# A change to a kernel

A Trainium2 kernel in Tile for eight cores. Each change is traced through the code before it is run; then its result is given, and at the end why.

## The inputs

From the reference program:

~~~python
D_MODEL = 1024
BATCH = 1
SEQ = 512
DEPTH = 2
BLOCK = 128
EPS = 1e-6
NEG = -1e30
MLA_HEADS = 8
MLA_Q_RANK = 256
MLA_KV_RANK = 128
MLA_NOPE = 64
MLA_ROPE = 32
MLA_V = 64
MLA_WIDTH = MLA_HEADS * MLA_V
ROPE_THETA = 10000.0
SWA_HEADS = 8
SWA_KV_HEADS = 2
SWA_GROUP = SWA_HEADS // SWA_KV_HEADS
SWA_HEAD_DIM = 64
SWA_WINDOW = 128
SWA_WIDTH = SWA_HEADS * SWA_HEAD_DIM
SWA_KV_WIDTH = SWA_KV_HEADS * SWA_HEAD_DIM
DIFF_HEADS = 4
DIFF_HEAD_DIM = 64
DIFF_WIDTH = DIFF_HEADS * 2 * DIFF_HEAD_DIM
REL_BUCKETS = 32
REL_MAX_DIST = 128
REL_HEADS = SWA_HEADS + DIFF_HEADS
N_BRANCH = 3
IN_SPLITS = (MLA_Q_RANK, MLA_KV_RANK, MLA_ROPE, MLA_WIDTH,
             SWA_WIDTH, SWA_KV_WIDTH, SWA_KV_WIDTH, SWA_WIDTH,
             DIFF_WIDTH, DIFF_WIDTH, DIFF_WIDTH, DIFF_WIDTH,
             N_BRANCH * D_MODEL)
IN_COLS = sum(IN_SPLITS)
kernel_name = "hybrid_mla_swa_diff_encoder"
_drawn_inputs = setup_float32
def setup_float32(seed: int = 0) -> dict:
    key = jax.random.key(0)
    ks = jax.random.split(key, 24)
    D, L = D_MODEL, DEPTH
    nrm = jax.random.normal
    f32 = jnp.float32
    return {
        "x": nrm(ks[0], (BATCH, SEQ, D), f32),
        "c": nrm(ks[1], (BATCH, D), f32),
        "w_ada": nrm(ks[2], (L, D, 3 * D), f32) * (0.5 * D ** -0.5),
        "b_ada": nrm(ks[3], (L, 3 * D), f32) * 0.01,
        "g_pre": 1.0 + 0.1 * nrm(ks[4], (L, D), f32),
        "g_post": 1.0 + 0.1 * nrm(ks[5], (L, D), f32),
        "w_in": nrm(ks[6], (L, D, IN_COLS), f32) * D ** -0.5,
        "g_q": 1.0 + 0.1 * nrm(ks[7], (L, MLA_Q_RANK), f32),
        "w_uq": nrm(ks[8], (L, MLA_Q_RANK, MLA_HEADS * (MLA_NOPE + MLA_ROPE)), f32) * MLA_Q_RANK ** -0.5,
        "g_kv": 1.0 + 0.1 * nrm(ks[9], (L, MLA_KV_RANK), f32),
        "w_ukv": nrm(ks[10], (L, MLA_KV_RANK, MLA_HEADS * (MLA_NOPE + MLA_V)), f32) * MLA_KV_RANK ** -0.5,
        "sink": nrm(ks[11], (L, SWA_HEADS), f32) * 0.5,
        "lam_q1": nrm(ks[12], (L, DIFF_HEAD_DIM), f32) * 0.1,
        "lam_k1": nrm(ks[13], (L, DIFF_HEAD_DIM), f32) * 0.1,
        "lam_q2": nrm(ks[14], (L, DIFF_HEAD_DIM), f32) * 0.1,
        "lam_k2": nrm(ks[15], (L, DIFF_HEAD_DIM), f32) * 0.1,
        "g_sub": 1.0 + 0.1 * nrm(ks[16], (L, 2 * DIFF_HEAD_DIM), f32),
        "w_o_mla": nrm(ks[17], (L, MLA_WIDTH, D), f32) * MLA_WIDTH ** -0.5,
        "w_o_swa": nrm(ks[18], (L, SWA_WIDTH, D), f32) * SWA_WIDTH ** -0.5,
        "w_o_diff": nrm(ks[19], (L, DIFF_WIDTH, D), f32) * DIFF_WIDTH ** -0.5,
        "w_out": nrm(ks[20], (L, D, D), f32) * D ** -0.5,
        "rel_bias": nrm(ks[21], (REL_BUCKETS, REL_HEADS), f32) * 0.5,
    }
def setup_float32(seed=0):
    import zlib
    import numpy as np
    out = dict(_drawn_inputs(seed))
    spreads = {}
    factors = {'b_ada': 3.018,
     'g_q': 8.0,
     'g_kv': 3.418,
     'sink': 32.763,
     'lam_q1': 3.156,
     'lam_k2': 13.18,
     'lam_q2': 2.846,
     'g_sub': 3.778,
     'rel_bias': 3.085}
    for name, (base, spread) in spreads.items():
        noise = np.random.default_rng([zlib.crc32(name.encode()), seed]).standard_normal(out[name].shape)
        drawn = base * np.exp(spread * noise) if base else spread * noise
        out[name] = __import__('jax').numpy.asarray(drawn.astype(out[name].dtype))
    for name, factor in factors.items():
        out[name] = (out[name] * factor).astype(out[name].dtype)
    return out
def setup_inputs():
    return {k: jnp.asarray(v).astype(jnp.bfloat16) for k, v in setup_float32(0).items()}
~~~

## The kernel

This version passes the check below. Parts that the changes do not touch are left out, as marked.

~~~python
import math
from contextlib import ExitStack
import ml_dtypes
import numpy as np
import concourse.bass as bass
from concourse import mybir
BF = mybir.dt.bfloat16
F32 = mybir.dt.float32
ACT = mybir.ActivationFunctionType
ALU = mybir.AluOpType
AX = mybir.AxisListType
D = 1024
S = 512
L = 2
EPS = 1e-6
# ... lines 16 to 18 left out
O_KB = 1440
O_ZB = 1696
O_QC = 2208
# ... lines 22 to 24 left out
O_G = 4256
GROUP = [list(range(8))]
# ... lines 27 to 46 left out
def _consts():
    bf = ml_dtypes.bfloat16
    ident = np.eye(128, dtype=np.float32).astype(bf)
    p = np.arange(128)
    pair = (p[:, None] % 64 == p[None, :] % 64).astype(np.float32)
# ... lines 52 to 65 left out
    sel = np.zeros((2, 128, 128), np.float32)
# ... lines 67 to 69 left out
def kernel(tc, ins, outs):
# ... lines 71 to 74 left out
    d_pair = nc.inline_tensor(c_pair, name="c_pair")
    d_tab = nc.inline_tensor(c_tab, name="c_tab")
    d_krtab = nc.inline_tensor(c_krtab, name="c_krtab")
# ... lines 78 to 80 left out
    pid = nc.sync.partition_id()
    half = pid % 2
    kvg = pid // 4
    dh = pid // 2
    pidv = nc.vector.partition_id()
    halfv = pidv % 2
    with ExitStack() as es:
        es.enter_context(tc.manual_schedule())
        wp = es.enter_context(tc.sbuf_pool(name="wp", bufs=1))
        tp = es.enter_context(tc.sbuf_pool(name="tp", bufs=1))
        ps_sc = es.enter_context(tc.psum_pool(name="ps_sc", bufs=2))
        ps_pj = es.enter_context(tc.psum_pool(name="ps_pj", bufs=2))
        ps_sm = es.enter_context(tc.psum_pool(name="ps_sm", bufs=2))
        def sc_tile():
            return ps_sc.tile([128, 2, 512], F32, name="sc")
        def pj_tile(shape=(128, 512)):
# ... lines 97 to 107 stand in the diff
        def wd(out, in_, depth=3):
            i = sd(out=out, in_=in_)
            if len(issued) >= depth:
# ... lines 111 to 121 stand in the diff
        for h in range(2):
# ... lines 123 to 130 stand in the diff
            f(out=t[:], in_=ins["w_ada"][l].rearrange("(p k) c -> p k c", k=8))
            wada[l] = t
        load_ada(0, sd)
        stg = wp.tile([88, 128], BF, name="stg")
        r0 = 0
        for n, m in (("b_ada", 24), ("g_pre", 8), ("g_post", 8), ("g_q", 2), ("g_kv", 1), ("g_sub", 1)):
# ... lines 137 to 165 stand in the diff
            wd(wo[0:64], ins["w_o_mla"][l].rearrange("(r p) c -> p r c", p=64))
            wd(wo[64:128], ins["w_o_swa"][l].rearrange("(r p) c -> p r c", p=64))
            wdf = wp.tile([128, 4, 128], BF, name=f"wod{l}", tag="wod")
            wd(wdf[:], ins["w_o_diff"][l].rearrange("(r p) c -> p r c", p=128))
            wt = wp.tile([128, 8, 1024], BF, name=f"wout{l}", tag="wout")
            s = ins["w_out"][l].rearrange("(k p) c -> p k c", p=128)
            for q in range(4):
                wd(wt[:, 2 * q:2 * q + 2, :], s[:, 2 * q:2 * q + 2, :])
            w["woms"], w["wod"], w["wout"] = wo, wdf, wt
        onehot = wp.tile([33, 2, 1024], BF, name="onehot")
        tabc = wp.tile([33, 2], BF, name="tabc")
# ... lines 177 to 184 stand in the diff
        A.activation(out=th[:], in_=cT[:], func=ACT.Tanh, scale=0.5)
        V.tensor_scalar(out=th[:], in0=th[:], scalar1=0.5, scalar2=0.5, op0=ALU.mult, op1=ALU.add)
        cact = wp.tile([128, 8], BF, name="c_act")
        V.tensor_tensor(out=cact[:], in0=th[:], in1=cT[:], op=ALU.mult)
        mhalf = wp.tile([128, 2], F32, name="mhalf")
        V.memset(mhalf[:], -0.5)
        def rsqrt(dst, ssq):
            pe = tp.tile([128, 1], F32, name="pe1", bufs=2)
            V.tensor_scalar(out=pe[:], in0=ssq, scalar1=EPS, scalar2=None, op0=ALU.add)
            P.tensor_tensor(out=dst, in0=pe[:], in1=mhalf[:, 0:1], op=ALU.pow)
# ... lines 195 to 202 left out
        def token_norm_T(xf):
            junk = tp.tile([128, 512], BF, name="junk")
            ssq = tp.tile([128, 1], F32, name="ssq", bufs=2)
            A.activation(out=junk[:], in_=xf[:], func=ACT.Square, scale=1.0 / 32, accum_out=ssq[:])
            r = pair_rsqrt(ssq)
            xr = tp.tile([128, 512], BF, name="xr")
            V.tensor_scalar(out=xr[:], in0=xf[:], scalar1=r[:], scalar2=None, op0=ALU.mult)
            pt = sm_tile([128, 4, 128], BF)
# ... lines 211 to 223 stand in the diff
            ps = sm_tile([128, 4], F32)
# ... lines 225 to 235 stand in the diff
            MOD[l] = (av, md)
        def gate_rows(l):
            av, md = MOD[l]
            gg = wp.tile([128, 8], BF, name=f"gg{l}")
            V.scalar_tensor_tensor(out=gg[:], in0=md[:, 16:24], scalar=0.25, in1=st[:, 64 + 8 * l:72 + 8 * l], op0=ALU.mult, op1=ALU.mult)
            ps = pj_tile()
            for k in range(8):
                h, j = divmod(k, 4)
                mm(ps[64 * h:64 * h + 64, 128 * j:128 * j + 128], lhsT=gg[:, k:k + 1].broadcast_to([128, 64]), rhs=ident[:], start=True, stop=True)
# ... lines 245 to 262 stand in the diff
            V.tensor_copy(tabb[:], tabc[:].unsqueeze(2).broadcast_to([33, 2, 128]))
            for v in range(2):
                for c in range(2):
                    ps = pj_tile()
# ... lines 267 to 276 left out
            rd(BS[:], 1, 383, 384)
        pst = sm_tile([128, 88], BF)
        T.transpose(pst[:], stg[:], ident[0:88, 0:88])
# ... lines 280 to 293 stand in the diff
        ropet = wp.tile([128, 512], F32, name="ropet")
        lt = wp.tile([1, 4, 128], BF, name="lamt")
        skt = wp.tile([1, 2], BF, name="skt")
# ... lines 297 to 306 left out
        def params():
# ... lines 308 to 321 left out
            for l in range(L):
# ... lines 323 to 327 left out
                for j in range(2):
                    g = st[:, 80 + 2 * l + j:81 + 2 * l + j]
                    for d0, d1, s0 in ((0, 96, 0), (96, 112, 80), (112, 128, 64)):
                        P.tensor_scalar(out=uqs[:, j, d0:d1], in0=wuq[:, l, j, s0:s0 + d1 - d0], scalar1=g, scalar2=None, op0=ALU.mult)
                ukvs = wp.tile([128, 128], BF, name=f"wukvs{l}")
                P.tensor_scalar(out=ukvs[:], in0=wukv[:, l, :], scalar1=st[:, 84 + l:85 + l], scalar2=None, op0=ALU.mult)
                W[l]["uq"], W[l]["ukv"] = uqs, ukvs
# ... lines 335 to 347 stand in the diff
                sq = tp.tile([128, 1], F32, name="lr_sq")
                jk = tp.tile([128, 256], BF, name="lr_jk")
                A.activation(out=jk[0:64, :], in_=ps[0:64, 0:256], func=ACT.Square, scale=1.0 / 16, accum_out=sq[0:64, :])
                A.activation(out=jk[64:128, 0:128], in_=ps[64:128, 0:128], func=ACT.Square, scale=math.sqrt(1.0 / 128), accum_out=sq[64:128, :])
                rr = tp.tile([128, 1], F32, name="lr_r")
                rsqrt(rr[:], sq[:])
# ... lines 354 to 394 stand in the diff
            def diff_scores(i):
                sc = sc_tile()
# ... lines 397 to 407 stand in the diff
                rd = tp.tile([128, 2], F32, name="rdd", bufs=2)
                V.reciprocal(rd[:], den[:, i, :])
                rl = tp.tile([128, 1], F32, name="rld", bufs=2)
                V.tensor_tensor(out=rl[:], in0=rd[:, 1:2], in1=w["nlam"], op=ALU.mult)
                A.activation(out=SB[:, i, 1, :], in_=SB[:, i, 1, :], func=ACT.Copy, scale=rl[:])
                a = tp.tile([128, 512], BF, name="ad", bufs=2)
                V.scalar_tensor_tensor(out=a[:], in0=SB[:, i, 0, :], scalar=rd[:, 0:1], in1=SB[:, i, 1, :], op0=ALU.mult, op1=ALU.add)
                return a
            def diff_T(i, a):
                pt = sm_tile([128, 4, 128], BF)
                for kt in range(4):
                    T.transpose(pt[:, kt, :], a[:, 128 * kt:128 * kt + 128], ident[:])
# ... lines 420 to 468 stand in the diff
            qTm = tp.tile([96, 512], BF, name="qTm")
# ... lines 470 to 489 stand in the diff
                for h in range(2):
                    b = 2 * h + u
                    lo, hi, o = band(b)
                    r = slice(64 * h, 64 * h + 64)
                    mm(sc[:, h, 0:128 * (hi - lo)], lhsT=q2[r, 128 * u:128 * u + 128], rhs=kT2[r, 128 * lo:128 * hi], start=True, stop=True)
                for h in range(2):
                    b = 2 * h + u
                    lo, hi, o = band(b)
# ... lines 498 to 556 stand in the diff
                    lo, hi, o = band(b)
                    for kt in range(lo, hi):
                        T.transpose(pt[:, n, :], pts[:, b, 128 * (kt - lo):128 * (kt - lo) + 128], ident[:])
# ... lines 560 to 596 stand in the diff
                mm(pc[:], lhsT=w["wod"][:, h, :], rhs=odG[:, 2 * h:2 * h + 2, :], start=(h == 0), stop=(h == 3))
# ... lines 598 to 610 stand in the diff
                    mm(pab[h][:, 0, 0:256], lhsT=w["woms"][0:64, r, :], rhs=oG[0:64, r, q], start=(r == 0), stop=(r == 7))
                    mm(pab[h][:, 1, 0:256], lhsT=w["woms"][64:128, r, :], rhs=oG[64:128, r, q], start=(r == 0), stop=(r == 7))
                V.scalar_tensor_tensor(out=ma[:, q], in0=gt[:, 0, q], scalar=1.0, in1=pab[h][:, 0, 0:256], op0=ALU.add, op1=ALU.mult)
# ... lines 614 to 621 stand in the diff
                    mm(py[64 * h:64 * h + 64, :], lhsT=mG[:, k, :], rhs=w["wout"][:, k, 512 * h:512 * h + 512], start=(k == 0), stop=(k == 7))
# ... lines 623 to 647 stand in the diff
        for k in range(8):
            h, j = divmod(k, 4)
            src = pt[:, j, 64 * h:64 * h + 64]
# ... lines 651 to 661 stand in the diff
~~~

## The check

Each version is built for the chip and then run in the instruction-level simulator with its race detector on. The run must end, and the outputs must be finite and agree with the reference within bounds. A version can fail by a data race, a semaphore race, a deadlock, NaN or inf, wrong values, a read of memory that it has not written, or a refusal by the build. The simulator fills memory that was never written with NaN and refuses most reads of bytes that still belong to an earlier tile. Tile gives a tile its slot at its first write; tiles of one tag take their slots in the order in which the code first writes them, while other ready work may be reordered; a deadlock over slots is found when the kernel is built. The race detector takes semaphore waits and drains, with what follows from them, as order. Queue order serves between TensorE's matmuls and transposes, except in the row-tile case below; on another engine it does not order a compute instruction's write after an earlier compute instruction's read, whatever the distance. It also counts as data races, when nothing orders them, two engines on one PSUM bank and 32-partition quadrant, reads included; two matmuls from different row tiles of one tiling mode into one bank and quadrant; and two Pool instructions in which different Q7 cores both read or both write the same 16 partitions, the cores being counted from each operand's start partition. A wait on an engine's compute instruction covers its earlier compute instructions. Most reads of SBUF or PSUM bytes last written under another tensor's name are refused, padding included.

## Change 1, to the kernel above

~~~diff
--- before.py
+++ after.py
@@ -97,11 +97,22 @@
             return ps_pj.tile(list(shape), F32, name="pj")
         def sm_tile(shape, dt):
             return ps_sm.tile(shape, dt, name="sm")
-        def gather(dst, src, pattern, kind="repeat"):
-            with tc.collective(replica_groups=GROUP, shared_outs=[dst], sems=1) as cc:
-                (recv,) = cc.sems
-                inc = cc.remote_dma_broadcast_einops(dst, src, remote_sem=recv, **{kind: pattern})
-                cc.wait_inc(recv, inc, acquire=[dst])
+        class Exchanges:
+            def __init__(self, dsts):
+                self.es = ExitStack()
+                self.cc = self.es.enter_context(tc.collective(replica_groups=GROUP, shared_outs=dsts, sems=len(dsts)))
+                self.left = list(self.cc.sems)
+            def send(self, dst, src, pattern, kind="repeat"):
+                sem = self.left.pop(0)
+                inc = self.cc.remote_dma_broadcast_einops(dst, src, remote_sem=sem, **{kind: pattern})
+                self.cc.wait_inc(sem, inc, acquire=[dst])
+            def close(self):
+                self.es.close()
+        T = nc.tensor
+        V = nc.vector
+        A = nc.scalar
+        P = nc.gpsimd
+        mm = T.matmul
         sd = nc.sync.dma_start
         sync_dep = mybir.DependencyInfo(mybir.DependencyClass.Sync, mybir.DependencyReason.DATA)
         issued = []
@@ -111,11 +122,8 @@
                 tc.add_manual_dep(i.ins, issued[-depth].ins.name, sync_dep, reason="pace")
             issued.append(i)
             return i
-        T = nc.tensor
-        V = nc.vector
-        A = nc.scalar
-        P = nc.gpsimd
-        mm = T.matmul
+        def hold(i, after):
+            tc.add_manual_dep(i.ins, after.ins.name, sync_dep, reason="pace")
         cT = wp.tile([128, 8], BF, name="cT")
         A.dma_start(out=cT[:], in_=ins["c"][0, :].rearrange("(p k) -> p k", p=128))
         x_bf = wp.tile([128, 512], BF, name="x_bf")
@@ -123,8 +131,13 @@
             sd(out=x_bf[64 * h:64 * h + 64, :], in_=ins["x"][0, :, 512 * h:512 * h + 512])
         ident = wp.tile([128, 128], BF, name="ident")
         A.dma_start(out=ident[:], in_=d_ident[:, :])
+        warm = wp.tile([1, 2], F32, name="warm")
+        V.memset(warm[:], 0.0)
+        A.activation(out=warm[:], in_=warm[:], func=ACT.Exp)
         pair = wp.tile([128, 128], F32, name="pair")
-        A.dma_start(out=pair[:], in_=d_pair[:, :])
+        for h in range(2):
+            r = slice(64 * h, 64 * h + 64)
+            V.tensor_copy(pair[r, :].rearrange("p (a b) -> p a b", a=2), ident[r, r].unsqueeze(1).broadcast_to([64, 2, 64]))
         wada = [None, None]
         def load_ada(l, f):
             t = wp.tile([128, 8, 384], BF, name=f"wada{l}", tag="wada")
@@ -137,29 +150,34 @@
             sd(out=stg[r0:r0 + 2 * m, :], in_=ins[n].rearrange("l (j p) -> (l j) p", p=128))
             r0 += 2 * m
         W = [dict() for _ in range(L)]
-        def win(l, name, offs, n, extra=None):
+        def win(l, name, offs, n, after=None):
             t = wp.tile([128, 8, n * len(offs) if isinstance(offs, list) else n], BF, name=f"w{name}{l}", tag="wg" if name == "g" else f"w{name}{l}")
             src = ins["w_in"][l]
             for i, off in enumerate(offs if isinstance(offs, list) else [offs]):
-                wd(t[:, :, n * i:n * i + n], src[:, bass.ds(off, n)].rearrange("(k p) c -> p k c", p=128))
+                d = wd(t[:, :, n * i:n * i + n], src[:, bass.ds(off, n)].rearrange("(k p) c -> p k c", p=128))
+                if after is not None:
+                    hold(d, after)
             W[l][name] = t
-        def load_lr(l):
+        def load_lr1(l):
             t = wp.tile([128, 8, 672], BF, name=f"wlr{l}")
-            src = ins["w_in"][l]
-            wd(t[:, :, 0:416], src[:, 0:416].rearrange("(k p) c -> p k c", p=128))
-            wd(t[:, :, 416:672], src[:, O_KB:O_KB + 256].rearrange("(k p) c -> p k c", p=128))
+            wd(t[:, :, 0:416], ins["w_in"][l][:, 0:416].rearrange("(k p) c -> p k c", p=128))
             W[l]["lr"] = t
+        def load_lr2(l, after=None):
+            i = wd(W[l]["lr"][:, :, 416:672], ins["w_in"][l][:, O_KB:O_KB + 256].rearrange("(k p) c -> p k c", p=128))
+            if after is not None:
+                hold(i, after)
         def load_a(l):
             win(l, "kc", O_KC + dh * 128, 128)
-            load_lr(l)
+            load_lr1(l)
+            load_lr2(l)
             win(l, "qc", O_QC + dh * 128, 128)
             win(l, "vc", O_VC + dh * 128, 128)
         def load_b(l):
             win(l, "z", [O_ZA + pid * 64, O_ZB + pid * 64], 64)
             win(l, "qb", O_QB + pid * 64, 64)
             win(l, "zc", O_ZC + dh * 128, 128)
-        def load_g(l):
-            win(l, "g", [O_G + b * 1024 + pid * 128 for b in range(3)], 128)
+        def load_g(l, after=None):
+            win(l, "g", [O_G + b * 1024 + pid * 128 for b in range(3)], 128, after)
         def load_o(l):
             w = W[l]
             wo = wp.tile([128, 8, 128], BF, name=f"woms{l}", tag="woms")
@@ -177,8 +195,10 @@
         V.memset(tabc[:], NEG)
         onesb = wp.tile([1, 128], F32, name="onesb")
         V.memset(onesb[:], 1.0)
-        mm4 = wp.tile([128, L, 4], F32, name="modm")
-        V.memset(mm4[:], 0.0)
+        xs = wp.tile([128, 520], BF, name="xs")
+        V.memset(xs[:, 512:520], 0.0)
+        mm1 = wp.tile([128, 4], F32, name="mm1")
+        V.memset(mm1[:], 0.0)
         lrb = wp.tile([128, 512], BF, name="lrb")
         V.memset(lrb[:], 0.0)
         th = wp.tile([128, 8], F32, name="c_th")
@@ -211,13 +231,23 @@
             for j in range(4):
                 T.transpose(pt[:, j, :], xr[:, 128 * j:128 * j + 128], ident[:])
             return pt
+        xrG = wp.tile([128, 8, 520], BF, name="xrG", tag="t8a")
+        mg1 = wp.tile([128, 8, 4], F32, name="mg1")
+        hT1 = wp.tile([128, 2, 8, 4, 64], BF, name="hT1")
+        def dests(l):
+            lrG = wp.tile([128, 8, 6, 64], BF, name=f"lrG{l}", tag="lrG")
+            odG = wp.tile([128, 8, 256], BF, name=f"odG{l}", tag="odG")
+            oG = wp.tile([128, 8, 512], BF, name=f"oG{l}", tag="oG")
+            mG = wp.tile([128, 8, 64], BF, name=f"mG{l}", tag="mG")
+            return lrG, odG, oG, mG
+        def opened(l, before, after):
+            t = dests(l)
+            lrG, odG, oG, mG = t
+            return t, Exchanges(before[:1] + [lrG[:]] + before[1:] + [odG[:], oG[64:128], oG[0:64], mG[:]] + after)
+        dst0, xc0 = opened(0, [xrG[:], mg1[:]], [hT1[:, 0], hT1[:, 1]])
         pt0 = token_norm_T(x_bf)
-        xrT = wp.tile([128, 8, 64], BF, name="xrT")
         for h in range(2):
-            V.tensor_copy(xrT[:, 4 * h:4 * h + 4, :], pt0[:, :, 64 * h:64 * h + 64])
-        xrG = wp.tile([128, 8, 8, 64], BF, name="xrG", tag="t8a")
-        gather(xrG[:].rearrange("p r k t -> p r (k t)"), xrT[:].rearrange("p k t -> p (k t)"), "R p f -> S p R f")
-        mg = wp.tile([128, L, 8, 4], F32, name="modg")
+            V.tensor_copy(xs[:, 256 * h:256 * h + 256].rearrange("p (j t) -> p j t", j=4), pt0[:, :, 64 * h:64 * h + 64])
         st = wp.tile([128, 88], F32, name="stT")
         MOD = [None, None]
         def ada(l):
@@ -225,11 +255,17 @@
             for j in range(3):
                 for k in range(8):
                     mm(ps[:, j:j + 1], lhsT=wada[l][:, k, 128 * j:128 * j + 128], rhs=cact[:, k:k + 1], start=(k == 0), stop=(k == 7))
-            V.tensor_copy(mm4[:, l, 0:3], ps[:, 0:3])
-            gather(mg[:, l], mm4[:, l, :], "R p f -> S p R f")
+            if l == 0:
+                last = V.tensor_copy(xs[:, 512:520].bitcast(F32)[:, 0:3], ps[:, 0:3])
+                xc0.send(xrG[:], xs[:], "R p f -> S p R f")
+            else:
+                last = V.tensor_copy(mm1[:, 0:3], ps[:, 0:3])
+                xc0.send(mg1[:], mm1[:], "R p f -> S p R f")
+            return last
         def mod(l):
             md = wp.tile([128, 24], F32, name=f"mod{l}")
-            V.tensor_tensor(out=md[:].rearrange("p (r j) -> p r j", j=3), in0=mg[:, l, :, 0:3],
+            src = xrG[:, :, 512:520].bitcast(F32) if l == 0 else mg1[:]
+            V.tensor_tensor(out=md[:].rearrange("p (r j) -> p r j", j=3), in0=src[:, :, 0:3],
                             in1=st[:, 24 * l:24 * l + 24].rearrange("p (r j) -> p r j", j=3), op=ALU.add)
             av = wp.tile([128, 8], F32, name=f"av{l}")
             V.scalar_tensor_tensor(out=av[:], in0=md[:, 8:16], scalar=1.0, in1=st[:, 48 + 8 * l:56 + 8 * l], op0=ALU.add, op1=ALU.mult)
@@ -245,18 +281,19 @@
             G = wp.tile([128, 512], F32, name=f"G{l}")
             A.copy(G[:], ps[:])
             W[l]["G"] = G
-        ada(0)
         win(0, "kc", O_KC + dh * 128, 128)
-        load_lr(0)
+        load_lr1(0)
+        last = ada(0)
+        load_lr2(0, after=last)
+        win(0, "qc", O_QC + dh * 128, 128)
+        krt = wp.tile([128, 64], F32, name="krt")
+        sd(out=krt[64:128, :], in_=d_krtab[bass.ds(pid * 64, 64), :])
         sd(out=onehot[:], in_=d_oh[:, :, :])
         sd(out=tabc[0:32, 0:1], in_=ins["rel_bias"][:, bass.ds(dh + 8, 1)])
         sd(out=tabc[0:32, 1:2], in_=ins["rel_bias"][:, bass.ds(pid, 1)])
-        win(0, "qc", O_QC + dh * 128, 128)
-        krt = wp.tile([128, 64], F32, name="krt")
-        sd(out=krt[64:128, :], in_=d_krtab[bass.ds(pid * 64, 64), :])
         win(0, "vc", O_VC + dh * 128, 128)
         tabb = wp.tile([33, 2, 128], BF, name="tabb")
-        bv = wp.tile([128, 2, 1024], BF, name="bv", tag="oG")
+        bv = wp.tile([128, 2, 1024], BF, name="bv", tag="wg")
         BS = wp.tile([128, 384], BF, name="B_swa")
         BD = wp.tile([128, 2, 512], BF, name="BD")
         def bias_rows():
@@ -280,14 +317,15 @@
         V.tensor_copy(st[:], pst[:])
         mod(0)
         av, md = MOD[0]
-        hT0 = wp.tile([128, 8, 8, 64], BF, name="hT0", tag="t8b")
+        hT0 = wp.tile([128, 2, 8, 4, 64], BF, name="hT0")
         for k in range(8):
-            if k in (1, 3, 5):
-                A.activation(out=hT0[:, :, k, :], in_=xrG[:, :, k, :], func=ACT.Identity, scale=av[:, k:k + 1], bias=md[:, k:k + 1])
+            dst, src = hT0[:, k // 4, :, k % 4, :], xrG[:, :, 64 * k:64 * k + 64]
+            if k in (1, 4, 6):
+                A.activation(out=dst, in_=src, func=ACT.Identity, scale=av[:, k:k + 1], bias=md[:, k:k + 1])
             else:
-                V.tensor_scalar(out=hT0[:, :, k, :], in0=xrG[:, :, k, :], scalar1=av[:, k:k + 1], scalar2=md[:, k:k + 1], op0=ALU.mult, op1=ALU.add)
+                V.tensor_scalar(out=dst, in0=src, scalar1=av[:, k:k + 1], scalar2=md[:, k:k + 1], op0=ALU.mult, op1=ALU.add)
         hOwn0 = wp.tile([128, 8, 64], BF, name="hOwn0")
-        V.tensor_copy(hOwn0[:].unsqueeze(1), hT0[:, bass.ds(pidv, 1), :, :])
+        V.tensor_copy(hOwn0[:].rearrange("p (a k) t -> p a k t", a=2).unsqueeze(2), hT0[:, :, bass.ds(pidv, 1), :, :])
         wuq = wp.tile([128, L, 2, 96], BF, name="wuq")
         wukv = wp.tile([128, L, 128], BF, name="wukv")
         sel = wp.tile([128, 128], BF, name="sel")
@@ -335,13 +373,15 @@
         def band(b):
             lo, hi = max(0, b - 1), min(4, b + 2)
             return lo, hi, lo - (b - 1)
-        def layer(l, hT, hOwn, xf):
+        def layer(l, hT, hOwn, xf, dst, xc):
             w = W[l]
+            lrG, odG, oG, mG = dst
             first, last = l == 0, l == L - 1
+            def hs(k, lo=0, hi=8):
+                return hT[:, k // 4, lo:hi, k % 4, :]
             kTd = tp.tile([128, 512], BF, name="kTd")
-            psl = [None]
             def do_lr():
-                ps = psl[0] = pj_tile()
+                ps = pj_tile()
                 for k in range(8):
                     mm(ps[0:64, 0:256], lhsT=hOwn[:, k, :], rhs=w["lr"][:, k, 0:256], start=(k == 0), stop=(k == 7))
                     mm(ps[64:128, 0:416], lhsT=hOwn[:, k, :], rhs=w["lr"][:, k, 256:672], start=(k == 0), stop=(k == 7))
@@ -354,41 +394,35 @@
                 ka = tp.tile([128, 32], F32, name="kr_a")
                 kb = tp.tile([128, 32], F32, name="kr_b")
                 hi = slice(64, 128)
+                A.copy(lrb[hi, 128:384], ps[hi, 160:416])
                 V.tensor_tensor(out=ka[hi, :], in0=ps[hi, 128:160], in1=krt[hi, 0:32], op=ALU.mult)
                 V.tensor_tensor(out=kb[hi, 0:16], in0=ps[hi, 144:160], in1=krt[hi, 32:48], op=ALU.mult)
                 V.tensor_tensor(out=kb[hi, 16:32], in0=ps[hi, 128:144], in1=krt[hi, 48:64], op=ALU.mult)
                 V.tensor_tensor(out=lrb[hi, 448:480], in0=ka[hi, :], in1=kb[hi, :], op=ALU.add)
-                A.copy(lrb[hi, 128:384], ps[hi, 160:416])
                 V.tensor_scalar(out=lrb[0:64, 0:256], in0=ps[0:64, 0:256], scalar1=rr[0:64, :], scalar2=None, op0=ALU.mult)
                 V.tensor_scalar(out=lrb[hi, 0:128], in0=ps[hi, 0:128], scalar1=rr[hi, :], scalar2=None, op0=ALU.mult)
             def do_kc():
                 ps = pj_tile()
                 for k in range(8):
-                    mm(ps[:], lhsT=w["kc"][:, k, :], rhs=hT[:, :, k, :], start=(k == 0), stop=(k == 7))
+                    mm(ps[:], lhsT=w["kc"][:, k, :], rhs=hs(k), start=(k == 0), stop=(k == 7))
                 A.copy(kTd[:], ps[:])
+            hH = tp.tile([128, 2, 4, 4, 64], BF, name="hH")
+            def half_copy():
+                V.tensor_copy(hH[:], hT[:, :, bass.ds(halfv * 4, 4), :, :])
             if first:
+                half_copy()
                 do_kc()
                 do_lr()
             else:
                 do_lr()
+                half_copy()
                 do_kc()
-            hH = tp.tile([128, 4, 8, 64], BF, name="hH")
-            V.tensor_copy(hH[:], hT[:, bass.ds(halfv * 4, 4), :, :])
             ps = pj_tile()
             for k in range(8):
-                mm(ps[:, 0:256], lhsT=w["qc"][:, k, :], rhs=hH[:, :, k, :], start=(k == 0), stop=(k == 7))
+                mm(ps[:, 0:256], lhsT=w["qc"][:, k, :], rhs=hH[:, k // 4, :, k % 4, :], start=(k == 0), stop=(k == 7))
             qTd = tp.tile([128, 256], BF, name="qTd")
             A.activation(out=qTd[:], in_=ps[:, 0:256], func=ACT.Copy, scale=0.125)
-            pt = sm_tile([128, 6, 64], BF)
-            for j in range(2):
-                T.transpose(pt[:, 2 * j:2 * j + 2, :].rearrange("p s t -> p (s t)"), lrb[:, 128 * j:128 * j + 128], ident[:])
-            for j in range(2, 4):
-                T.transpose(pt[:, 2 + j, :], lrb[64:128, 128 * j:128 * j + 128], ident[64:128, 64:128])
-            lrT = tp.tile([128, 6, 64], BF, name="lrT")
-            V.tensor_copy(lrT[:], pt[:])
-            lrG = wp.tile([128, 8, 6, 64], BF, name=f"lrG{l}", tag="lrG")
-            gather(lrG[:].rearrange("p r s t -> p r (s t)"), lrT[:].rearrange("p s t -> p (s t)"), "R p f -> S p R f")
-            SB = tp.tile([128, 2, 2, 512], F32, name="SBd")
+            SB = tp.tile([128, 2, 2, 512], F32, name="SBd", tag="SB")
             mxd = tp.tile([128, 2, 2], F32, name="mxd")
             nmd = tp.tile([128, 2, 2], F32, name="nmd")
             den = tp.tile([128, 2, 2], F32, name="dend")
@@ -397,11 +431,13 @@
                 for c in range(2):
                     r = slice(64 * c, 64 * c + 64)
                     mm(sc[:, c, :], lhsT=qTd[r, 128 * i:128 * i + 128], rhs=kTd[r, :], start=True, stop=True)
+                return sc
+            def diff_exp(i, sc):
                 for c in range(2):
                     V.tensor_tensor_reduce(out=SB[:, i, c, :], in0=sc[:, c, :], in1=BD[:, i, :], scale=1.0, scalar=-3.0e38,
                                            op0=ALU.add, op1=ALU.max, accum_out=mxd[:, i, c:c + 1])
                 V.tensor_scalar(out=nmd[:, i, :], in0=mxd[:, i, :], scalar1=-1.0, scalar2=None, op0=ALU.mult)
-                for c in range(2):
+                for c in (1, 0):
                     A.activation(out=SB[:, i, c, :], in_=SB[:, i, c, :], func=ACT.Exp, bias=nmd[:, i, c:c + 1], accum_out=den[:, i, c:c + 1])
             ATs = [None, None]
             def diff_combine(i):
@@ -420,49 +456,55 @@
                 at = tp.tile([128, 4, 128], BF, name="adT", bufs=2)
                 A.copy(at[:], pt[:])
                 ATs[i] = at
-            diff_scores(0)
+            sc = diff_scores(0)
+            pt = sm_tile([128, 6, 64], BF)
+            for j in range(2):
+                T.transpose(pt[:, 2 * j:2 * j + 2, :].rearrange("p s t -> p (s t)"), lrb[:, 128 * j:128 * j + 128], ident[:])
+            for j in range(2, 4):
+                T.transpose(pt[:, 2 + j, :], lrb[64:128, 128 * j:128 * j + 128], ident[64:128, 64:128])
+            lrT = tp.tile([128, 6, 64], BF, name="lrT", bufs=2)
+            V.tensor_copy(lrT[:], pt[:])
+            xc.send(lrG[:].rearrange("p r s t -> p r (s t)"), lrT[:].rearrange("p s t -> p (s t)"), "R p f -> S p R f")
+            diff_exp(0, sc)
+            if first:
+                params()
             ps = pj_tile()
             for i in range(4):
                 for k in range(8):
                     for h in range(2):
-                        mm(ps[64 * h:64 * h + 64, 128 * i:128 * i + 128], lhsT=hT[:, 2 * i + h, k, :], rhs=w["vc"][:, k, :], start=(k == 0), stop=(k == 7))
+                        mm(ps[64 * h:64 * h + 64, 128 * i:128 * i + 128], lhsT=hT[:, k // 4, 2 * i + h, k % 4, :], rhs=w["vc"][:, k, :],
+                           start=(k == 0), stop=(k == 7))
+            sc = diff_scores(1)
+            a0 = diff_combine(0)
             vd = tp.tile([128, 4, 128], BF, name="vd")
-            V.tensor_copy(vd[:], ps[:].rearrange("p (i c) -> p i c", i=4))
-            if first:
-                params()
-            diff_scores(1)
-            a0 = diff_combine(0)
+            A.copy(vd[:], ps[:].rearrange("p (i c) -> p i c", i=4))
+            diff_exp(1, sc)
             ps = pj_tile()
             for k in range(8):
-                mm(ps[:], lhsT=w["z"][:, k, :], rhs=hT[:, :, k, :], start=(k == 0), stop=(k == 7))
+                mm(ps[:], lhsT=w["z"][:, k, :], rhs=hs(k), start=(k == 0), stop=(k == 7))
+            diff_T(0, a0)
             szT = tp.tile([128, 512], BF, name="szT")
-            t = tp.tile([128, 512], F32, name="zt")
+            t = tp.tile([128, 512], F32, name="zt", tag="f2a")
             A.activation(out=t[:], in_=ps[:], func=ACT.Tanh, scale=0.5)
             V.scalar_tensor_tensor(out=szT[:], in0=t[:], scalar=1.0, in1=ps[:], op0=ALU.add, op1=ALU.mult)
-            diff_T(0, a0)
             a1 = diff_combine(1)
             ps = pj_tile()
             for k in range(8):
                 for h in range(2):
-                    mm(ps[64 * h:64 * h + 64, 0:256], lhsT=w["qb"][:, k, :], rhs=hT[:, 4 * h:4 * h + 4, k, :], start=(k == 0), stop=(k == 7))
+                    mm(ps[64 * h:64 * h + 64, 0:256], lhsT=w["qb"][:, k, :], rhs=hs(k, 4 * h, 4 * h + 4), start=(k == 0), stop=(k == 7))
             q2 = tp.tile([128, 256], BF, name="q2")
             V.tensor_scalar(out=q2[:], in0=ps[:, 0:256], scalar1=0.125, scalar2=None, op0=ALU.mult)
-            diff_T(1, a1)
+            ps = pj_tile()
+            for k in range(8):
+                mm(ps[:, 0:256], lhsT=w["zc"][:, k, :], rhs=hH[:, k // 4, :, k % 4, :], start=(k == 0), stop=(k == 7))
+            t2 = tp.tile([128, 256], F32, name="zt2")
+            A.activation(out=t2[:], in_=ps[:, 0:256], func=ACT.Tanh, scale=0.5)
+            szc = tp.tile([128, 256], F32, name="szc")
+            V.scalar_tensor_tensor(out=szc[:], in0=t2[:], scalar=1.0, in1=ps[:, 0:256], op0=ALU.add, op1=ALU.mult)
             ps = pj_tile()
             mm(ps[:], lhsT=sel[:], rhs=lrG[:, :, 3, :], start=True, stop=True)
             kT2 = tp.tile([128, 512], BF, name="kT2")
             A.copy(kT2[:], ps[:])
-            ps = pj_tile()
-            for i in range(4):
-                for h in range(2):
-                    r = slice(64 * h, 64 * h + 64)
-                    mm(ps[r, 64 * i:64 * i + 64], lhsT=lrG[:, 2 * i + h, 4, :], rhs=sel[:, 0:64], start=True, stop=True)
-            for i in range(4):
-                for h in range(2):
-                    r = slice(64 * h, 64 * h + 64)
-                    mm(ps[r, 256 + 64 * i:320 + 64 * i], lhsT=lrG[:, 2 * i + h, 1, :], rhs=w["ukv"][:, 64:128], start=True, stop=True)
-            vsm = tp.tile([128, 8, 64], BF, name="vsm")
-            A.copy(vsm[:].rearrange("p i c -> p (i c)"), ps[:])
             ps = pj_tile()
             for j in range(2):
                 mm(ps[:], lhsT=w["uq"][:, j, :], rhs=lrG[:, :, 2 * j, :], start=(j == 0), stop=(j == 1))
@@ -470,20 +512,14 @@
             rt = tp.tile([96, 512], BF, name="rope_t")
             V.tensor_tensor(out=qTm[0:96, :], in0=ps[0:96, :], in1=ropet[0:96, :], op=ALU.mult)
             V.tensor_tensor(out=rt[64:96, :], in0=ps[96:128, :], in1=ropet[96:128, :], op=ALU.mult)
-            V.tensor_tensor(out=qTm[64:96, :], in0=qTm[64:96, :], in1=rt[64:96, :], op=ALU.add)
+            diff_T(1, a1)
             ps = pj_tile()
             mm(ps[0:64, :], lhsT=w["ukv"][:, 0:64], rhs=lrG[:, :, 1, :], start=True, stop=True)
             kTm = tp.tile([96, 512], BF, name="kTm")
             A.copy(kTm[0:64, :], ps[0:64, :])
             P.tensor_copy(kTm[64:96, :].rearrange("p (r t) -> p r t", r=8), lrG[64:96, :, 5, :])
-            ps = pj_tile()
-            for k in range(8):
-                mm(ps[:, 0:256], lhsT=w["zc"][:, k, :], rhs=hH[:, :, k, :], start=(k == 0), stop=(k == 7))
-            t2 = tp.tile([128, 256], F32, name="zt2")
-            A.activation(out=t2[:], in_=ps[:, 0:256], func=ACT.Tanh, scale=0.5)
-            szc = tp.tile([128, 256], F32, name="szc")
-            V.scalar_tensor_tensor(out=szc[:], in0=t2[:], scalar=1.0, in1=ps[:, 0:256], op0=ALU.add, op1=ALU.mult)
-            SBs = tp.tile([128, 4, 384], F32, name="SBs")
+            P.tensor_tensor(out=qTm[64:96, :], in0=qTm[64:96, :], in1=rt[64:96, :], op=ALU.add)
+            SBs = tp.tile([128, 4, 384], F32, name="SBs", tag="SB")
             mxs = tp.tile([128, 4], F32, name="mxs")
             for u in range(2):
                 sc = sc_tile()
@@ -498,59 +534,66 @@
                     n = 128 * (hi - lo)
                     V.tensor_tensor_reduce(out=SBs[:, b, 0:n], in0=sc[:, h, 0:n], in1=BS[:, 128 * o:128 * o + n], scale=1.0, scalar=-3.0e38,
                                            op0=ALU.add, op1=ALU.max, accum_out=mxs[:, b:b + 1])
+            ps = pj_tile()
+            for i in range(4):
+                for c, slot, rhs in ((0, 4, sel[:, 0:64]), (256, 1, w["ukv"][:, 64:128])):
+                    for h in range(2):
+                        mm(ps[64 * h:64 * h + 64, c + 64 * i:c + 64 * i + 64], lhsT=lrG[:, 2 * i + h, slot, :], rhs=rhs, start=True, stop=True)
+            vsm = tp.tile([128, 8, 64], BF, name="vsm")
+            A.copy(vsm[:].rearrange("p i c -> p (i c)"), ps[:])
             nms = tp.tile([128, 4], F32, name="nms")
             V.tensor_scalar(out=nms[:], in0=mxs[:], scalar1=w["sink"], scalar2=-1.0, op0=ALU.max, op1=ALU.mult)
             dens = tp.tile([128, 4], F32, name="dens")
             es_ = tp.tile([128, 4], F32, name="es")
             pts = tp.tile([128, 4, 384], BF, name="pts")
-            A.activation(out=es_[:], in_=nms[:], func=ACT.Exp, bias=w["sink"])
-            for b in (0, 2, 1, 3):
+            for b in range(4):
                 lo, hi, o = band(b)
                 n = 128 * (hi - lo)
                 A.activation(out=pts[:, b, 0:n], in_=SBs[:, b, 0:n], func=ACT.Exp, bias=nms[:, b:b + 1], accum_out=dens[:, b:b + 1])
+            A.activation(out=es_[:], in_=nms[:], func=ACT.Exp, bias=w["sink"])
             odn = tp.tile([128, 2, 128], BF, name="odn")
+            pod = sm_tile([128, 2, 128], F32)
             for i in range(2):
-                po = sm_tile([128, 128], F32)
                 for kt in range(4):
-                    mm(po[:], lhsT=ATs[i][:, kt, :], rhs=vd[:, kt, :], start=(kt == 0), stop=(kt == 3))
-                jk = tp.tile([128, 128], BF, name="od_j", bufs=2)
-                sq = tp.tile([128, 1], F32, name="od_sq", bufs=2)
-                A.activation(out=jk[:], in_=po[:], func=ACT.Square, scale=math.sqrt(1.0 / 128), accum_out=sq[:])
-                rr = tp.tile([128, 1], F32, name="od_r", bufs=2)
-                rsqrt(rr[:], sq[:])
-                V.tensor_scalar(out=odn[:, i, :], in0=po[:], scalar1=rr[:], scalar2=None, op0=ALU.mult)
+                    mm(pod[:, i, :], lhsT=ATs[i][:, kt, :], rhs=vd[:, kt, :], start=(kt == 0), stop=(kt == 3))
             msc = 96.0 ** -0.5
             nmm = tp.tile([128, 4], F32, name="nmm")
             denm = tp.tile([128, 4], F32, name="denm")
             ptm = tp.tile([128, 4, 512], BF, name="ptm")
+            scm = []
             for b2 in range(2):
                 sc = sc_tile()
                 for i in range(2):
                     b = 2 * b2 + i
                     mm(sc[:, i, :], lhsT=qTm[:, 128 * b:128 * b + 128], rhs=kTm[:], start=True, stop=True)
+                scm.append(sc)
+            osq = tp.tile([128, 2], F32, name="od_sq")
+            for i in range(2):
+                jk = tp.tile([128, 128], BF, name="od_j", bufs=2)
+                A.activation(out=jk[:], in_=pod[:, i, :], func=ACT.Square, scale=math.sqrt(1.0 / 128), accum_out=osq[:, i:i + 1])
+            oe = tp.tile([128, 2], F32, name="od_e")
+            V.tensor_scalar(out=oe[:], in0=osq[:], scalar1=EPS, scalar2=None, op0=ALU.add)
+            orr = tp.tile([128, 2], F32, name="od_r")
+            P.tensor_tensor(out=orr[:], in0=oe[:], in1=mhalf[:], op=ALU.pow)
+            for b2 in range(2):
                 nm_ = tp.tile([128, 2], F32, name="nm_raw", bufs=2)
-                V.tensor_reduce(out=nm_[:], in_=sc[:], axis=AX.X, op=ALU.max, negate=True)
+                V.tensor_reduce(out=nm_[:], in_=scm[b2][:], axis=AX.X, op=ALU.max, negate=True)
                 V.tensor_scalar(out=nmm[:, 2 * b2:2 * b2 + 2], in0=nm_[:], scalar1=msc, scalar2=None, op0=ALU.mult)
+                if b2 == 0:
+                    for i in range(2):
+                        V.tensor_scalar(out=odn[:, i, :], in0=pod[:, i, :], scalar1=orr[:, i:i + 1], scalar2=None, op0=ALU.mult)
                 for i in range(2):
                     b = 2 * b2 + i
-                    A.activation(out=ptm[:, b, :], in_=sc[:, i, :], func=ACT.Exp, scale=msc, bias=nmm[:, b:b + 1], accum_out=denm[:, b:b + 1])
-            pt = sm_tile([128, 2, 128], BF)
-            for i in range(2):
-                T.transpose(pt[:, i, :], odn[:, i, :], ident[:])
-            odT = tp.tile([128, 256], BF, name="odT")
-            V.scalar_tensor_tensor(out=odT[:], in0=pt[:].rearrange("p b q -> p (b q)"), scalar=w["gsub"][:], in1=szc[:], op0=ALU.mult, op1=ALU.mult)
-            odG = wp.tile([128, 8, 256], BF, name=f"odG{l}", tag="odG")
-            gather(odG[:], odT[:], "R p f -> S p R f")
+                    A.activation(out=ptm[:, b, :], in_=scm[b2][:, i, :], func=ACT.Exp, scale=msc, bias=nmm[:, b:b + 1], accum_out=denm[:, b:b + 1])
             gt = tp.tile([128, 3, 512], BF, name="gt")
             def gate(b):
                 ps = pj_tile()
                 for k in range(8):
-                    mm(ps[:], lhsT=w["g"][:, k, 128 * b:128 * b + 128], rhs=hT[:, :, k, :], start=(k == 0), stop=(k == 7))
+                    mm(ps[:], lhsT=w["g"][:, k, 128 * b:128 * b + 128], rhs=hs(k), start=(k == 0), stop=(k == 7))
                 A.activation(out=gt[:, b, :], in_=ps[:], func=ACT.Tanh, scale=0.5)
             gate(2)
-            oms = tp.tile([128, 4, 128], BF, name="oms")
-            po = sc_tile()
-            for b2 in range(2):
+            po = pj_tile()
+            def swa_T(b2):
                 pt = sm_tile([128, 5, 128], BF)
                 n = 0
                 for b in (2 * b2, 2 * b2 + 1):
@@ -560,37 +603,67 @@
                         n += 1
                 at = tp.tile([128, 5, 128], BF, name="psT", bufs=2)
                 (V.tensor_copy if b2 else A.copy)(at[:], pt[:])
+                return at
+            def swa_pv(b2, at):
                 n = 0
                 for b in (2 * b2, 2 * b2 + 1):
                     lo, hi, o = band(b)
                     for kt in range(lo, hi):
-                        mm(po[:, 0, 64 * b:64 * b + 64], lhsT=at[:, n, :], rhs=vsm[:, kt, :], start=(kt == lo), stop=(kt == hi - 1))
+                        mm(po[:, 64 * b:64 * b + 64], lhsT=at[:, n, :], rhs=vsm[:, kt, :], start=(kt == lo), stop=(kt == hi - 1))
                         n += 1
+            at0 = swa_T(0)
+            at1 = swa_T(1)
             V.tensor_tensor(out=dens[:], in0=dens[:], in1=es_[:], op=ALU.add)
             rcs = tp.tile([128, 4], F32, name="rcs")
             V.reciprocal(rcs[:], dens[:])
-            V.tensor_tensor(out=oms[:, :, 64:128], in0=po[:, 0, 0:256].rearrange("p (b c) -> p b c", b=4),
+            swa_pv(0, at0)
+            swa_pv(1, at1)
+            oms = tp.tile([128, 4, 128], BF, name="oms")
+            V.tensor_tensor(out=oms[:, :, 64:128], in0=po[:, 0:256].rearrange("p (b c) -> p b c", b=4),
                             in1=rcs[:].unsqueeze(2).broadcast_to([128, 4, 64]), op=ALU.mult)
+            pt = sm_tile([128, 2, 128], BF)
+            for i in range(2):
+                T.transpose(pt[:, i, :], odn[:, i, :], ident[:])
+            odT = tp.tile([128, 256], BF, name="odT", bufs=2)
+            V.scalar_tensor_tensor(out=odT[:], in0=pt[:].rearrange("p b q -> p (b q)"), scalar=w["gsub"][:], in1=szc[:], op0=ALU.mult, op1=ALU.mult)
+            xc.send(odG[:], odT[:], "R p f -> S p R f")
+            oT = tp.tile([128, 512], BF, name="oT", bufs=2)
+            def o_out(h):
+                r = slice(64 * h, 64 * h + 64)
+                pt = sm_tile([128, 4, 128], BF)
+                for b in range(4):
+                    T.transpose(pt[r, b, :], oms[:, b, r], ident[:])
+                V.tensor_tensor(out=oT[r, :], in0=pt[r].rearrange("p b q -> p (b q)"), in1=szT[r, :], op=ALU.mult)
+                xc.send(oG[r], oT[r, :], "R p f -> S p R f")
+            gate(0)
+            o_out(1)
             rcm = tp.tile([128, 4], F32, name="rcm")
             V.reciprocal(rcm[:], denm[:])
-            for b in range(4):
+            po = pj_tile()
+            def mla_T(b):
                 pt = sm_tile([128, 4, 128], BF)
                 for kt in range(4):
                     T.transpose(pt[:, kt, :], ptm[:, b, 128 * kt:128 * kt + 128], ident[:])
                 at = tp.tile([128, 4, 128], BF, name="pmT", bufs=2)
                 (V.tensor_copy if b % 2 else A.copy)(at[:], pt[:])
+                return at
+            def mla_pv(b, at):
                 for kt in range(4):
-                    mm(po[:, 1, 64 * b:64 * b + 64], lhsT=at[:, kt, :], rhs=vsm[:, 4 + kt, :], start=(kt == 0), stop=(kt == 3))
-            V.tensor_tensor(out=oms[:, :, 0:64], in0=po[:, 1, 0:256].rearrange("p (b c) -> p b c", b=4),
+                    mm(po[:, 64 * b:64 * b + 64], lhsT=at[:, kt, :], rhs=vsm[:, 4 + kt, :], start=(kt == 0), stop=(kt == 3))
+            at0 = mla_T(0)
+            at1 = mla_T(1)
+            mla_pv(0, at0)
+            at0 = mla_T(2)
+            mla_pv(1, at1)
+            at1 = mla_T(3)
+            mla_pv(2, at0)
+            mla_pv(3, at1)
+            V.tensor_tensor(out=oms[:, :, 0:64], in0=po[:, 0:256].rearrange("p (b c) -> p b c", b=4),
                             in1=rcm[:].unsqueeze(2).broadcast_to([128, 4, 64]), op=ALU.mult)
-            pt = sm_tile([128, 4, 128], BF)
-            for b in range(4):
-                T.transpose(pt[:, b, :], oms[:, b, :], ident[:])
-            oT = tp.tile([128, 512], BF, name="oT")
-            V.tensor_tensor(out=oT[:], in0=pt[:].rearrange("p b q -> p (b q)"), in1=szT[:], op=ALU.mult)
-            oG = wp.tile([128, 8, 512], BF, name=f"oG{l}", tag="oG")
-            gather(oG[:], oT[:], "R p f -> S p R f")
-            gate(0)
+            if first:
+                ada(1)
+                mod(1)
+            o_out(0)
             gate(1)
             pc = pj_tile()
             for h in range(4):
@@ -598,13 +671,11 @@
             mc = tp.tile([128, 512], F32, name="mc")
             V.scalar_tensor_tensor(out=mc[:], in0=gt[:, 2, :], scalar=1.0, in1=pc[:], op0=ALU.add, op1=ALU.mult)
             if first:
-                ada(1)
-                mod(1)
                 gate_rows(1)
             pab = [sc_tile(), sc_tile()]
-            mT = tp.tile([128, 8, 64], BF, name="mT")
-            ma = tp.tile([128, 512], F32, name="ma")
-            mb = tp.tile([128, 512], F32, name="mb")
+            mT = tp.tile([128, 8, 64], BF, name="mT", bufs=2)
+            ma = tp.tile([128, 512], F32, name="ma", tag="f2a")
+            mb = tp.tile([128, 512], F32, name="mb", tag="f2b")
             for h in range(2):
                 q = slice(256 * h, 256 * h + 256)
                 for r in range(8):
@@ -614,8 +685,7 @@
                 P.tensor_tensor(out=mc[:, q], in0=mc[:, q], in1=ma[:, q], op=ALU.add)
                 V.scalar_tensor_tensor(out=mb[:, q], in0=gt[:, 1, q], scalar=1.0, in1=pab[h][:, 1, 0:256], op0=ALU.add, op1=ALU.mult)
                 V.tensor_tensor(out=mT[:, 4 * h:4 * h + 4, :].rearrange("p s t -> p (s t)"), in0=mb[:, q], in1=mc[:, q], op=ALU.add)
-            mG = wp.tile([128, 8, 64], BF, name=f"mG{l}", tag="mG")
-            gather(mG[:], mT[:], "R p S t -> S p R t", kind="rearrange")
+            xc.send(mG[:], mT[:], "R p S t -> S p R t", kind="rearrange")
             py = pj_tile()
             for k in range(8):
                 for h in range(2):
@@ -623,25 +693,23 @@
             junk = tp.tile([128, 512], BF, name="junk")
             ssq = tp.tile([128, 1], F32, name="ssq", bufs=2)
             A.activation(out=junk[:], in_=py[:], func=ACT.Square, scale=1.0 / 128, accum_out=ssq[:])
+            u = tp.tile([128, 512], F32, name="u", tag="f2b")
+            V.tensor_tensor(out=u[:], in0=py[:], in1=w["G"][:], op=ALU.mult)
             r = pair_rsqrt(ssq)
-            yt = tp.tile([128, 512], F32, name="yt")
-            V.scalar_tensor_tensor(out=yt[:], in0=py[:], scalar=r[:], in1=w["G"][:], op0=ALU.mult, op1=ALU.mult)
-            xn = wp.tile([128, 512], BF if last else F32, name=f"xf{l + 1}")
-            V.tensor_tensor(out=xn[:], in0=yt[:], in1=xf[:], op=ALU.add)
-            return xn
+            return u, r
         bias_rows()
         bias_read()
         load_small()
         load_b(0)
+        load_ada(1, wd)
         load_g(0)
         load_o(0)
-        load_ada(1, wd)
         load_a(1)
         load_b(1)
-        load_g(1)
-        load_o(1)
         gate_rows(0)
-        x1 = layer(0, hT0, hOwn0, x_bf)
+        u, r = layer(0, hT0, hOwn0, x_bf, dst0, xc0)
+        x1 = wp.tile([128, 512], F32, name="x1")
+        V.scalar_tensor_tensor(out=x1[:], in0=u[:], scalar=r[:], in1=x_bf[:], op0=ALU.mult, op1=ALU.add)
         av, md = MOD[1]
         pt = token_norm_T(x1)
         hOwn1 = wp.tile([128, 8, 64], BF, name="hOwn1")
@@ -651,11 +719,22 @@
             if k % 2 == 0:
                 V.tensor_scalar(out=hOwn1[:, k, :], in0=src, scalar1=av[:, k:k + 1], scalar2=md[:, k:k + 1], op0=ALU.mult, op1=ALU.add)
             else:
-                A.activation(out=hOwn1[:, k, :], in_=src, func=ACT.Identity, scale=av[:, k:k + 1], bias=md[:, k:k + 1])
-        hT1 = wp.tile([128, 8, 8, 64], BF, name="hT1", tag="t8a")
-        gather(hT1[:].rearrange("p r k t -> p r (k t)"), hOwn1[:].rearrange("p k t -> p (k t)"), "R p f -> S p R f")
-        x2 = layer(1, hT1, hOwn1, x1)
-        xG = wp.tile([128, 8, 512], BF, name="xG", tag="t8b")
-        gather(xG[:], x2[:], "R p f -> S p R f")
-        for h in range(2):
-            sd(out=out[0, :, 512 * h:512 * h + 512].rearrange("(r t) c -> t r c", t=64), in_=xG[64 * h:64 * h + 64])
+                last = A.activation(out=hOwn1[:, k, :], in_=src, func=ACT.Identity, scale=av[:, k:k + 1], bias=md[:, k:k + 1])
+            if j == 3:
+                xc0.send(hT1[:, h].rearrange("p r k t -> p r (k t)"), hOwn1[:, 4 * h:4 * h + 4, :].rearrange("p k t -> p (k t)"), "R p f -> S p R f")
+        xc0.close()
+        xG = wp.tile([128, 2, 8, 256], BF, name="xG", tag="t8a")
+        dst1, xc1 = opened(1, [], [xG[:, 0], xG[:, 1]])
+        load_g(1, last)
+        load_o(1)
+        u, r = layer(1, hT1, hOwn1, x1, dst1, xc1)
+        x2 = wp.tile([128, 2, 256], BF, name="x2")
+        for c in range(2):
+            q = slice(256 * c, 256 * c + 256)
+            V.scalar_tensor_tensor(out=x2[:, c, :], in0=u[:, q], scalar=r[:], in1=x1[:, q], op0=ALU.mult, op1=ALU.add)
+            xc1.send(xG[:, c], x2[:, c, :], "R p f -> S p R f")
+        for c in range(2):
+            for h in range(2):
+                (sd, A.dma_start)[h](out=out[0, :, 512 * h + 256 * c:512 * h + 256 * c + 256].rearrange("(r t) c -> t r c", t=64),
+                                     in_=xG[64 * h:64 * h + 64, c])
+        xc1.close()
~~~

### Trace

1. Hunks in order.
- `gather` becomes `Exchanges`: one collective with one semaphore per destination.
- `T, V, A, P, mm` move up. `hold` is new, as is the [1,2] tile `warm`. `pair` is now built from `ident`.
- `load_lr` splits in two, and `win` and `load_g` take `after`.
- `xs` [128,520] and `mm1` replace `xrT` and `mm4`. `xrG` grows to 520 columns (tag `t8a`), with `mg1`, an untagged `hT1`, and `dests`/`opened`.
- `ada` and `mod` use a bitcast tail of `xs` and `xrG`. `bv` moves to tag `wg`. `hT0` becomes [128,2,8,4,64].
- Layer: new indices `hs`/`hH`. `SBd`/`SBs` share tag `SB`, `zt`/`ma` share `f2a`, `mb`/`u` share `f2b`. `pod` holds both diff outputs. `po` moves to `pj`, `o_out` sends halves, and `ada(1)` moves up.
- Tail: `x1`, two sends into `hT1`, `xc1`, two sends into `xG`, four output DMAs.

2. Do the semaphores run out or get paired differently on different cores? `opened(0)` lists xrG, lrG, mg1, odG, oG[64:128], oG[0:64], mG, hT1[:,0] and hT1[:,1]: nine. The sends are xrG, lrG, odG, oG upper, mg1 (`ada(1)` inside layer 0), oG lower, mG, hT1 0 and hT1 1: nine. The order differs from the list at mg1, but `self.left.pop(0)` hands out semaphores by send order, and every core runs the same text. `opened(1, [], ...)` lists seven and seven are sent. Within one collective each semaphore serves one send, so no wait can be met by the increments of another of its sends.

3. Can a peer overwrite layer 0's gathered data with layer 1's? `lrG1`, `odG1`, `oG1` and `mG1` share one-slot tags with layer 0 and are first offered in `opened(1, ...)`, after `xc0.close()`. Layer 0's last readers (lrG by matmuls and the `kTm` copy, odG by `pc`, oG by `pab`, mG by `py`) all precede that. `xG` takes `t8a` from `xrG`, whose readers are `mod(0)` and the eight `hT0` writes. The slot rule covers this locally, and `shared_outs` is the line that hands it to peers. How the collective signals readiness is not printed.

4. Are sources overwritten while being sent? `lrT`, `odT`, `oT` and `mT` now have `bufs=2`, so layer 1 uses the other slot. `xs`, `mm1` and `x2` are each filled once for their sends. `oT[64:128]` is being sent while V writes `oT[0:64]`: disjoint partitions. `hOwn1[:, 0:4]` is being sent while k=4..7 are written: disjoint bytes.

5. `xs` bytes. Columns 256h+64j+t receive `pt0[:, j, 64h+t]`, so chunk k=4h+j lies at 64k, which is what `xrG[:, :, 64 * k:64 * k + 64]` reads. The tail 512:520 is 16 bytes at offset 1024, four fp32. Three come from `ps[:, 0:3]`, and the fourth is zero by `V.memset(xs[:, 512:520], 0.0)`. A row of `xrG` is 1040 bytes, or 260 fp32, so the bitcast stays aligned. Could fp32 halves seen as bf16 count as NaN? They travel through a same-dtype DMA, and the only arithmetic reader is `mod`, through `.bitcast(F32)`; the `hT0` reads stop at column 512. No computation sees them as bf16.

6. `hT` layout, checked at k=0, 5 and 7. `dst = hT0[:, k // 4, :, k % 4, :]` puts k=5 at [1,:,1], and `hs(5)` reads the same place. `hH` takes ranks `halfv*4` onward with both halves kept, and is read as `hH[:, k // 4, :, k % 4, :]`. `hOwn0` becomes [128,2,1,4,64] on both sides. The `hT1[:, h]` send carries four chunks of 64, 256 columns, per rank.

7. Shared SBUF slots, first writes in code order. Tag `wg`: `bv` is written in `bias_rows()`, before `load_g(0)`, and `wg1` comes after layer 0. `SB`: `SBd` is last read in `diff_combine(1)`, which precedes the first `SBs` write. `f2a`: `zt` is read into `szT` long before `ma`. `f2b`: `mb` is read into `mT`, and only then is `u` written. Each earlier tile ends before the next is begun, so no cycle forms. For its slot `wada1` waits for the matmuls of `ada(0)`.

8. Space. Growth is about 8192 for the extra untagged hT, 128 for xrG and 3328 for the doubled sources. Savings are 6144 from `SB` and about 4096 from `f2a`/`f2b`. The net is a little over 1 KiB. The total cannot be formed from the printed lines.

9. PSUM: sc is 2×2 banks, pj 2 and sm 2, eight in all. Can the long-held tiles jam? `pod` takes one sm slot. Its readers need only A, V and P, and the two `swa_T` tiles come after them. The SWA `po` is first written at `swa_pv(0)`, after `gate(2)`, and is consumed by `oms[:, :, 64:128]` before `gate(0)`. The MLA `po` spans no other pj tile. `scm` holds both sc slots, and `pab` comes after their exponentials. Late binding of `po` is safe because `swa_pv` runs before the rebinding.

10. Accumulation. In `pod`, group 1's start clears the bank's bits after group 0 has finished; the Trainium skill on PSUM says bits, not data, are cleared, so group 0's sums stay. The same holds for the sequential groups in `po`. The z, qb and vc groups for h=0 and 1 lie in different quadrants.

11. PSUM engine conflicts: A and V both read `pod`. V's scaling needs `orr`, which needs both Squares, so they are ordered. In `do_lr` the moved `A.copy` and V read one bank, as do Square and `u` on `py`. The semaphores come from Tile's same-bank tracking, not queue order.

12. New operands. The `P.tensor_tensor` on `qTm[64:96]` is SBUF only, with out, in0 and in1 all starting at partition 64, so the same cores touch the same partitions. `kTm` is other memory. `orr` uses all of `mhalf`, which is wholly set. `o_out` transposes [128,64] onto `pt[r]`, starting at partition 0 or 64, which is a legal column tile, and reads only that half. `pair` repeats the 64×64 identity twice per half, matching `p % 64 == q % 64`.

13. Hang by moved waits? `mod(1)` makes V wait for every core's mg1 send, but each send needs only that core's `wada1` and earlier work. `load_lr2(0, after=last)` waits on a V copy that needs loads issued earlier. `load_g(1, last)` waits on `hOwn1`, which needs no later load.

14. Output: `x2[:, c]` holds columns 256c onward of each half, and the DMAs write 512h+256c. `r` is factored out: (py·G)·r + x, the same value. `params()` still precedes the first use of `nlam`.

15. Weighing: no certain fault stands. The riskiest access is a peer's write into a layer 1 destination that reuses a layer 0 slot; it is closed by `xc0.close()` followed by `opened(1, ...)` with those tiles in `shared_outs`. The residue is unprinted behaviour of a long-lived collective. The forecast is that it passes.

Verdict before the run: it passes the check (chance of passing: 73 in 100).

### Result

The version produced NaN or inf.

~~~text
concourse.bass_interp.WorkerFailure: Worker process crashed during simulation: 1 (exit code 1), 6 (exit code 1)
Worker 1 raised bass_rust.NonfiniteError: xs_142 has 1 nan elements, 0.0015024038461538462%
(The other workers' errors are in this exception's `raised`, and on stderr.)
~~~

## Trying a fix

Step 5 raised this very question and ruled it out wrongly. One NaN in 0.0015024038461538462% means 66560 elements, 128 x 520: all of `xs` counted in bf16, as `xc0.send(xrG[:], xs[:], ...)` reads it. The likely element is the low half of a `ps` fp32 stored in the tail. The copy's dtype must suit both parts.

~~~diff
--- before.py
+++ after.py
@@ -196,6 +196,6 @@
         onesb = wp.tile([1, 128], F32, name="onesb")
         V.memset(onesb[:], 1.0)
-        xs = wp.tile([128, 520], BF, name="xs")
-        V.memset(xs[:, 512:520], 0.0)
+        xs = wp.tile([128, 260], F32, name="xs")
+        V.memset(xs[:, 256:260], 0.0)
         mm1 = wp.tile([128, 4], F32, name="mm1")
         V.memset(mm1[:], 0.0)
@@ -232,5 +232,5 @@
                 T.transpose(pt[:, j, :], xr[:, 128 * j:128 * j + 128], ident[:])
             return pt
-        xrG = wp.tile([128, 8, 520], BF, name="xrG", tag="t8a")
+        xrG = wp.tile([128, 8, 260], F32, name="xrG", tag="t8a")
         mg1 = wp.tile([128, 8, 4], F32, name="mg1")
         hT1 = wp.tile([128, 2, 8, 4, 64], BF, name="hT1")
@@ -248,5 +248,5 @@
         pt0 = token_norm_T(x_bf)
         for h in range(2):
-            V.tensor_copy(xs[:, 256 * h:256 * h + 256].rearrange("p (j t) -> p j t", j=4), pt0[:, :, 64 * h:64 * h + 64])
+            V.tensor_copy(xs[:, 128 * h:128 * h + 128].bitcast(BF).rearrange("p (j t) -> p j t", j=4), pt0[:, :, 64 * h:64 * h + 64])
         st = wp.tile([128, 88], F32, name="stT")
         MOD = [None, None]
@@ -257,5 +257,5 @@
                     mm(ps[:, j:j + 1], lhsT=wada[l][:, k, 128 * j:128 * j + 128], rhs=cact[:, k:k + 1], start=(k == 0), stop=(k == 7))
             if l == 0:
-                last = V.tensor_copy(xs[:, 512:520].bitcast(F32)[:, 0:3], ps[:, 0:3])
+                last = V.tensor_copy(xs[:, 256:259], ps[:, 0:3])
                 xc0.send(xrG[:], xs[:], "R p f -> S p R f")
             else:
@@ -265,5 +265,5 @@
         def mod(l):
             md = wp.tile([128, 24], F32, name=f"mod{l}")
-            src = xrG[:, :, 512:520].bitcast(F32) if l == 0 else mg1[:]
+            src = xrG[:, :, 256:260] if l == 0 else mg1[:]
             V.tensor_tensor(out=md[:].rearrange("p (r j) -> p r j", j=3), in0=src[:, :, 0:3],
                             in1=st[:, 24 * l:24 * l + 24].rearrange("p (r j) -> p r j", j=3), op=ALU.add)
@@ -320,5 +320,5 @@
         hT0 = wp.tile([128, 2, 8, 4, 64], BF, name="hT0")
         for k in range(8):
-            dst, src = hT0[:, k // 4, :, k % 4, :], xrG[:, :, 64 * k:64 * k + 64]
+            dst, src = hT0[:, k // 4, :, k % 4, :], xrG[:, :, 32 * k:32 * k + 32].bitcast(BF)
             if k in (1, 4, 6):
                 A.activation(out=dst, in_=src, func=ACT.Identity, scale=av[:, k:k + 1], bias=md[:, k:k + 1])
~~~

Both ends become fp32 with the same 1040-byte rows. A pair of finite bf16 values read as fp32 takes its exponent from the upper one, so it is finite; the tail is genuine fp32. Local bf16 reads stop before the tail. The new risk is `bitcast` from the wider to the narrower dtype, which no printed line uses. Space is unchanged. A later fault among the long-lived exchanges could still be hidden, but passing is likelier. Chance of passing: 72 in 100.

The patched version passed the check.

The run confirms that the fp32 view gets past the check and that `bitcast` from the wider to the narrower dtype builds. It does not show whether the tile's dtype or the access's dtype was judged, and the patched version was not run on a chip. The patch only quiets the check: the bytes sent and the values computed stay the same. Sending the fp32 values from an F32 tile of their own, as `mm4` was sent before the change, was not tried.

## Why change 1 failed

The send reads the fp32 tail of `xs` as bf16, and this simulator stops on a NaN in what is read, even for a send that only moves bytes. Such a read fails only where the bits form a nonfinite value of the narrower dtype. A low half can hold any bit pattern, and an all-ones exponent field with a nonzero fraction is a NaN. If the bits were uniform, about 1.5 of a core's 128 × 3 = 384 low halves would have that exponent. The failed run names one NaN element in `xs` on worker 1. Before the change the fp32 values sat in `mm4`, an F32 tile with its own `gather`.

On a chip the send would only move these bytes and `mod` would read them back as fp32, so only the checker objects.

The trace in hindsight. Step 5 reached the place and closed it with "No computation sees them as bf16". That assumed, unchecked, that only arithmetic readers are examined. The check lists "NaN or inf" among the failures without limiting it to the outputs, and `xs` is passed whole to `xc0.send(xrG[:], xs[:], "R p f -> S p R f")`. Setting the low halves against a 1-in-256 exponent pattern would have shown a NaN to be likely on some of eight cores.

Step 10 also errs: it lists z among groups split by h, but `mm(ps[:], lhsT=w["z"][:, k, :], rhs=hs(k)` is a single group over all 128 output partitions. That slip does not touch the verdict.

To carry over. When a change packs fp32 data into a bf16 tile by bitcast, check the bit patterns as bf16 wherever a copy or send reads the tile as bf16, since this simulator can flag a NaN there even if no arithmetic reads it so. Declaring such a mixed tile fp32 and bitcasting its finite bf16 part is safe against that check.
